# A change to a kernel

A Trainium2 kernel in Tile. Each change is traced through the code before it is run; then its result is given, and at the end why.

## The inputs

From the reference program:

~~~python
D_MODEL = 1024
BATCH = 1
SEQ = 512
DEPTH = 1
N_MEM = 256
MEM_HEADS = 4
MEM_HEAD_DIM = 128
MEM_WIDTH = MEM_HEADS * MEM_HEAD_DIM
D_RNN = 3 * D_MODEL // 4
LRU_BLOCK = 64
N_LRU_BLOCKS = D_RNN // LRU_BLOCK
CONV_WIDTH = 4
LRU_C = 8.0
DIL_GROUPS = ((128, 1), (512, 4), (2048, 16))
N_DIL_GROUPS = len(DIL_GROUPS)
HEADS_PER_GROUP = 4
DIL_HEAD_DIM = 64
N_DIL_HEADS = N_DIL_GROUPS * HEADS_PER_GROUP
DIL_QKV_WIDTH = 3 * N_DIL_HEADS * DIL_HEAD_DIM
DIL_OUT_WIDTH = HEADS_PER_GROUP * DIL_HEAD_DIM
NUM_BUCKETS = 32
MAX_DISTANCE = 2048
N_BRANCHES = 3
D_FF = 4 * D_MODEL
EPS = 1e-6
NEG = -1e30
SPLITS = (D_RNN, 2 * D_RNN, 2 * D_RNN + DIL_QKV_WIDTH, 2 * D_RNN + DIL_QKV_WIDTH + MEM_WIDTH)
D_IN = 2 * D_RNN + DIL_QKV_WIDTH + MEM_WIDTH + N_BRANCHES * D_MODEL
kernel_name = "hybrid_rglru_dilated_attn_memxattn_block"
_drawn_inputs = setup_inputs
def setup_inputs(seed: int = 0) -> dict:
    key = jax.random.key(seed)
    ks = jax.random.split(key, 24)
    f32 = jnp.float32
    def nrm(k, shape, fan_in):
        return jax.random.normal(k, shape, f32) * (fan_in ** -0.5)
    def gain(k, n):
        return 1.0 + 0.05 * jax.random.normal(k, (n,), f32)
    u = jax.random.uniform(ks[11], (D_RNN,), f32, 0.9, 0.999)
    sig = u ** (1.0 / LRU_C)
    lam = jnp.log(sig) - jnp.log1p(-sig)
    return {
        "x": jax.random.normal(ks[0], (BATCH, SEQ, D_MODEL), f32),
        "mem": jax.random.normal(ks[1], (BATCH, N_MEM, D_MODEL), f32),
        "g_mix": gain(ks[2], D_MODEL),
        "w_in": nrm(ks[3], (D_MODEL, D_IN), D_MODEL),
        "b_gate": 0.01 * jax.random.normal(ks[4], (N_BRANCHES * D_MODEL,), f32),
        "conv_w": nrm(ks[5], (CONV_WIDTH, D_RNN), CONV_WIDTH),
        "conv_b": 0.01 * jax.random.normal(ks[6], (D_RNN,), f32),
        "w_rg_a": nrm(ks[7], (N_LRU_BLOCKS, LRU_BLOCK, LRU_BLOCK), LRU_BLOCK),
        "b_rg_a": 0.01 * jax.random.normal(ks[8], (D_RNN,), f32),
        "w_rg_x": nrm(ks[9], (N_LRU_BLOCKS, LRU_BLOCK, LRU_BLOCK), LRU_BLOCK),
        "b_rg_x": 0.01 * jax.random.normal(ks[10], (D_RNN,), f32),
        "lru_lambda": lam,
        "w_lru_out": nrm(ks[12], (D_RNN, D_MODEL), D_RNN),
        "rel_bias": 0.1 * jax.random.normal(ks[13], (NUM_BUCKETS, N_DIL_HEADS), f32),
        "w_dil_out": nrm(ks[14], (DIL_OUT_WIDTH, D_MODEL), DIL_OUT_WIDTH),
        "g_mem": gain(ks[15], D_MODEL),
        "w_mem_kv": nrm(ks[16], (D_MODEL, 2 * MEM_WIDTH), D_MODEL),
        "w_mem_out": nrm(ks[17], (MEM_WIDTH, D_MODEL), MEM_WIDTH),
        "w_out": nrm(ks[18], (D_MODEL, D_MODEL), D_MODEL),
        "g_mlp": gain(ks[19], D_MODEL),
        "w_mlp_in": nrm(ks[20], (D_MODEL, D_FF), D_MODEL),
        "w_mlp_out": nrm(ks[21], (D_FF, D_MODEL), D_FF),
        "g_final": gain(ks[22], D_MODEL),
    }
def setup_inputs(seed=0):
    import zlib
    import numpy as np
    out = dict(_drawn_inputs(seed))
    spreads = {}
    factors = {'g_mix': 2.949,
     'b_gate': 23.781,
     'conv_b': 3.254,
     'b_rg_a': 64.0,
     'b_rg_x': 57.903,
     'rel_bias': 6.605,
     'g_mem': 8.0,
     'g_mlp': 4.768}
    for name, (base, spread) in spreads.items():
        noise = np.random.default_rng([zlib.crc32(name.encode()), seed]).standard_normal(out[name].shape)
        drawn = base * np.exp(spread * noise) if base else spread * noise
        out[name] = __import__('jax').numpy.asarray(drawn.astype(out[name].dtype))
    for name, factor in factors.items():
        out[name] = (out[name] * factor).astype(out[name].dtype)
    return out
~~~

## The kernel

This version passes the check below. Parts that the changes do not touch are left out, as marked.

~~~python
import math
from contextlib import ExitStack
import numpy as np
import concourse.bass as bass
import concourse.tile as tile
from concourse import mybir
from concourse._compat import with_exitstack
from concourse.masks import make_identity
F32 = mybir.dt.float32
F32R = mybir.dt.float32r
AF = mybir.ActivationFunctionType
ALU = mybir.AluOpType
AX = mybir.AxisListType
P = 128
S = 512
D = 1024
KT = D // P
NT = S // P
D_RNN = 768
NC_LRU = D_RNN // P
D_FF = 4096
N_MEM = 256
HPG = 4
HD = 64
EPS = 1e-6
NEG = -1e30
O_LRU = 0
O_GELU = D_RNN
O_Q = 2 * D_RNN
O_K = O_Q + 768
O_V = O_K + 768
O_QM = O_V + 768
O_G = O_QM + 512
NUM_BUCKETS = 32
MAX_DISTANCE = 2048
def _bucket(dist):
    max_exact = NUM_BUCKETS // 2
    df = np.maximum(dist, 1).astype(np.float32)
    large = max_exact + (np.log(df / np.float32(max_exact)) / np.float32(math.log(MAX_DISTANCE / max_exact))
                         * np.float32(NUM_BUCKETS - max_exact)).astype(np.int32)
    large = np.minimum(large, NUM_BUCKETS - 1)
    return np.where(dist < max_exact, dist, large)
# ... lines 43 to 62 left out
def _head_select():
    s = np.zeros((HPG, 2, P), np.float32)
    for hp in range(2):
        for p in range(P):
            s[2 * hp + p // HD, hp, p] = 1.0
    return s
class _Engine:
    def __init__(self, tc, eng):
        self.tc, self.eng, self.pin = tc, eng, False
    def __getattr__(self, name):
        fn = getattr(self.eng, name)
        def call(*a, **k):
            r = fn(*a, **k)
            if self.pin:
                self.tc.keep_in_program_order(r)
            return r
        return call
class _Interleave:
    def __init__(self):
        self.t = 0.0
        self.side = []
    def add(self, gen, delay=0.0):
        self.side.append([self.t + delay, gen])
    def _poll(self):
        again = True
        while again:
            again = False
            for e in list(self.side):
                if e[0] <= self.t:
                    again = True
                    try:
                        e[0] = self.t + next(e[1])
                    except StopIteration:
                        self.side.remove(e)
    def tick(self, us):
        self.t += us
        self._poll()
    def until(self, done):
        while not done():
            self.t = max(self.t, min(e[0] for e in self.side))
            self._poll()
    def drain(self):
        self.until(lambda: not self.side)
@with_exitstack
def hybrid_block(ctx: ExitStack, tc: tile.TileContext, x, mem, g_mix, w_in, b_gate, conv_w, conv_b,
# ... lines 108 to 110 left out
    V, A, G = (_Engine(tc, e) for e in (nc.vector, nc.scalar, nc.gpsimd))
    PE = nc.tensor
    sch = _Interleave()
    cst = ctx.enter_context(tc.tile_pool(name="cst", bufs=1))
    big = ctx.enter_context(tc.tile_pool(name="big", bufs=1))
    sm = ctx.enter_context(tc.tile_pool(name="sm", bufs=1, side="right"))
    sm.tile([P, 40], F32, name="pad")
    wp = ctx.enter_context(tc.tile_pool(name="wp", bufs=1, side="right"))
    mid_ctx = ctx.enter_context(ExitStack())
    mid = mid_ctx.enter_context(tc.tile_pool(name="mid", bufs=1))
    pp = ctx.enter_context(tc.tile_pool(name="pp", bufs=8, space=bass.MemoryType.PSUM))
    dp = ctx.enter_context(tc.tile_pool(name="dp", bufs=1, space=bass.MemoryType.DRAM))
    def psum():
        return pp.tile([P, 512], F32, name="ps", tag="ps")
    def f(t):
        return t.bitcast(F32)
    def split_w(src, n1, n2, lo_eng=None):
        hi = wp.tile([P, n1, n2], F32R, name="whi", tag="whi", bufs=4)
        A.activation(hi, src, AF.Copy)
        lo = wp.tile([P, n1, n2], F32R, name="wlo", tag="wlo", bufs=4)
        (lo_eng or V).tensor_sub(lo, src, f(hi))
        return hi, lo
    def raw_tile(n1, n2):
        return wp.tile([P, n1, n2], F32, name="raw", tag="raw", bufs=2)
    def cols(w, c0, n, k0=0, nk=None):
        nk = (w.shape[0] // P) if nk is None else nk
        return w[k0 * P:(k0 + nk) * P, c0:c0 + n].rearrange("(k p) n -> p k n", p=P)
    def slab(parts):
        raw = raw_tile(KT, 256)
        if parts[0][0] is parts[1][0] and parts[0][1] + P == parts[1][1]:
            nc.sync.dma_start(raw, cols(parts[0][0], parts[0][1], 256))
        else:
            for i, (w, c0) in enumerate(parts):
                nc.sync.dma_start(raw[:, :, i * P:(i + 1) * P], cols(w, c0, P))
        return [split_w(raw[:, :, i * P:(i + 1) * P], KT, P) for i in range(len(parts))]
    def mm3(ps, w, act, nk, k0=0, us=0.648):
        whi, wlo = w
        for k in range(nk):
            ah, al = act(k)
            PE.matmul(ps, whi[:, k0 + k, :], ah, start=k == 0, stop=False)
            PE.matmul(ps, whi[:, k0 + k, :], al, start=False, stop=False)
            PE.matmul(ps, wlo[:, k0 + k, :], ah, start=False, stop=k == nk - 1)
            if k % 2 == 1 and k < nk - 1:
                sch.tick(2 * us)
    ident = cst.tile([P, P], F32, name="ident")
    make_identity(nc, ident)
    nhalf = cst.tile([P, 1], F32, name="nhalf")
    V.memset(nhalf, -0.5)
    hT = (big.tile([P, KT, S], F32R, name="hT_hi", tag="hT_hi"),
          big.tile([P, KT, S], F32R, name="hT_lo", tag="hT_lo"))
    def rstd(xt, sq, tag):
        ss = sm.tile([P, 1], F32, name="ss", tag="ss" + tag, bufs=2)
        A.activation(sq, xt, AF.Square, accum_out=ss)
        return rstd_of(ss, tag)
    def rstd_of(ss, tag):
        ms = sm.tile([P, 1], F32, name="ms", tag="ms" + tag, bufs=2)
        V.tensor_scalar(ms, ss, 1.0 / D, EPS, op0=ALU.mult, op1=ALU.add)
        rs = sm.tile([P, 1], F32, name="rs", tag="rs" + tag, bufs=2)
        G.tensor_tensor(rs, ms, nhalf, op=ALU.pow)
        return rs
    def norm(xt, hn, gb, tag):
        rs = rstd(xt, hn, tag)
        V.scalar_tensor_tensor(hn, xt, rs, gb, op0=ALU.mult, op1=ALU.mult)
    def transp(hn, dst, t):
        for half in range(2):
            ps = psum()
            for k in range(4):
                c = half * 4 + k
                PE.transpose(ps[:, k * P:(k + 1) * P], hn[:, c * P:(c + 1) * P], ident)
            pv = ps.rearrange("p (k n) -> p k n", k=4)
            hv = dst[0][:, half * 4:half * 4 + 4, t * P:(t + 1) * P]
            A.activation(hv, pv, AF.Copy)
            V.tensor_sub(dst[1][:, half * 4:half * 4 + 4, t * P:(t + 1) * P], pv, f(hv))
    def bcast(dst, g):
        nc.sync.dma_start(dst, bass.AP(tensor=g.tensor, offset=g.offset, ap=[[0, P], [1, D]]))
    def half_proj(items, act, evac, mid):
        pss = [psum() for _ in items]
        for half in range(2):
            sl = slice(half * 256, half * 256 + 256)
            for ps, (whi, wlo) in zip(pss, items):
                for k in range(KT):
                    ah, al = act[0][:, k, sl], act[1][:, k, sl]
                    PE.matmul(ps[:, sl], whi[:, k, :], ah, start=k == 0, stop=False)
                    PE.matmul(ps[:, sl], whi[:, k, :], al, start=False, stop=False)
            for ps, (whi, wlo) in zip(pss, items):
                for k in range(KT):
                    PE.matmul(ps[:, sl], wlo[:, k, :], act[0][:, k, sl], start=False, stop=k == KT - 1)
            if half == 0:
                mid()
        for i, ps in enumerate(pss):
            evac(i, ps)
    xr = x.rearrange("o (t p) d -> p (o t) d", p=P)
    vec = cst.tile([P, 72], F32, name="vec")
    vh = cst.tile([P, 72], F32, name="vh")
    hs = cst.tile([HPG, 2, P], F32R, name="hs")
    T0 = mid.tile([P, HPG, 256], F32, name="T0")
    T12 = mid.tile([P, HPG, 2, P], F32, name="T12")
    st_ctx = ctx.enter_context(ExitStack())
    st = st_ctx.enter_context(tc.tile_pool(name="start", bufs=1))
    xs = [st.tile([P, D], F32, name=f"x{t}") for t in range(NT)]
    gb = st.tile([P, D], F32, name="gb")
# ... lines 212 to 222 left out
    V.pin = A.pin = G.pin = True
    hns = [st.tile([P, D], F32, name="hn", bufs=2) for t in range(2)]
    rs = [rstd(xs[t], hns[t], "x") for t in range(2)]
    for t in range(2):
        V.scalar_tensor_tensor(hns[t], xs[t], rs[t], gb, op0=ALU.mult, op1=ALU.mult)
# ... lines 228 to 231 left out
    hns += [st.tile([P, D], F32, name="hn", bufs=2) for t in range(2)]
# ... lines 233 to 235 left out
    V.scalar_tensor_tensor(hns[3], xs[3], rs3, gb, op0=ALU.mult, op1=ALU.mult)
    vrow = st.tile([72, P], F32, name="vrow")
# ... lines 238 to 241 left out
    oh = st.tile([NUM_BUCKETS + 1, 3, 384], F32, name="oh")
    nc.sync.dma_start(oh, onehot)
    rb = st.tile([NUM_BUCKETS + 1, 12], F32, name="rb")
    V.memset(rb, NEG)
    nc.sync.dma_start(rb[0:NUM_BUCKETS], rel_bias)
    hsr = st.tile([HPG, 2, P], F32, name="hsr")
    nc.sync.dma_start(hsr, headsel)
    def hmov(k):
        return hT[0][:, k, :], hT[1][:, k, :]
    ylru = {}
    lpool = {}
    def t512(name, bufs=1, dt=F32):
        return lpool["p"].tile([P, S], dt, name=name, bufs=bufs)
    def lru_x(c, px):
        xl = lpool["p"].tile([P, 640], F32, name="xl", bufs=2)[:, 0:S + 3]
# ... lines 257 to 268 left out
    def lru_gelu(c, pg):
        gl = t512("gl", 3)
        A.activation(gl, pg, AF.Copy)
        u = t512("u")
        A.activation(u, gl, AF.Square)
        V.tensor_scalar(u, u, 0.044715, 1.0, op0=ALU.mult, op1=ALU.add)
        V.tensor_mul(u, u, gl)
        A.activation(u, u, AF.Tanh, scale=math.sqrt(2.0 / math.pi))
        V.scalar_tensor_tensor(gl, u, 1.0, gl, op0=ALU.add, op1=ALU.mult)
        return gl
# ... lines 279 to 287 left out
        A.activation(tt, pr, AF.Tanh, bias=vh[:, 30 + c:31 + c], scale=0.5)
        ti = t512("ti")
        A.activation(ti, pi, AF.Tanh, bias=vh[:, 36 + c:37 + c], scale=0.5)
        V.scalar_tensor_tensor(xc, ti, 1.0, xc, op0=ALU.add, op1=ALU.mult)
        rc = t512("rc", 1)
        A.activation(rc, tt, AF.Exp, bias=nsp[:, c:c + 1], scale=nsp[:, c:c + 1])
        A.activation(tt, tt, AF.Tanh, bias=sp2[:, c:c + 1], scale=sp2[:, c:c + 1])
        return tt, ti, rc
    def lru_scan(c, tt, e_, rc, bx, gl):
        V.tensor_scalar(rc, rc, 0.5, 0.5, op0=ALU.mult, op1=ALU.add)
        V.scalar_tensor_tensor(e_, tt, 1.0, rc, op0=ALU.add, op1=ALU.mult)
        V.scalar_tensor_tensor(rc, e_, 2.0, rc, op0=ALU.subtract, op1=ALU.mult, reverse0=True)
        sq = t512("sq", 1)
        A.activation(sq, tt, AF.Sqrt)
        V.scalar_tensor_tensor(tt, tt, 1.0, rc, op0=ALU.subtract, op1=ALU.mult, reverse0=True)
        V.tensor_mul(sq, sq, rc)
        V.tensor_mul(sq, sq, bx)
        V.tensor_tensor_scan(rc, tt, sq, 0.0, op0=ALU.mult, op1=ALU.add)
        V.scalar_tensor_tensor(gl, gl, 0.5, rc, op0=ALU.mult, op1=ALU.mult)
        y = big.tile([P, 2, S], F32R, name="y", tag="y4", bufs=6)
# ... lines 308 to 311 left out
    def start_rest():
        for t in (2, 3):
            transp(hns[t], hT, t)
    def small_consts():
        ps = psum()
        PE.transpose(ps[:, 0:72], vrow, ident[:72, :72])
        V.tensor_copy(vec, ps[:, 0:72])
        V.tensor_scalar(vh, vec, 0.5, None, op0=ALU.mult)
        bvec = st.tile([HPG, 3, 384], F32, name="bvec")
# ... lines 321 to 326 left out
        bd = dp.tile([HPG, 3, 384], F32, name="bd")
        G.dma_start(bd, bvec)
        bw = dp.tile([P, n_], F32, name="bw")
# ... lines 330 to 333 left out
    first = {}
    half_proj(first_w, hT, lambda i, ps: first.__setitem__(i, ps), start_rest)
    small_consts()
    V.pin = A.pin = G.pin = False
    st_ctx.close()
    sp2 = cst.tile([P, NC_LRU], F32, name="sp2")
    nsp = cst.tile([P, NC_LRU], F32, name="nsp")
    lam = vec[:, 42:48]
    def tiny(name):
        return sm.tile([P, NC_LRU], F32, name=name)
# ... lines 344 to 346 left out
        V.tensor_tensor(ab, ng, lam, op=ALU.max)
        A.activation(ee, ab, AF.Exp, scale=-1.0)
        V.tensor_scalar(zz, ee, 2.0, None, op0=ALU.add)
# ... lines 350 to 357 left out
        V.tensor_scalar(ng, ng, 0.0, 2.0, op0=ALU.max, op1=ALU.mult)
        V.scalar_tensor_tensor(sp2, acc, 4.0, ng, op0=ALU.mult, op1=ALU.add)
        V.tensor_scalar(nsp, sp2, -2.0, None, op0=ALU.mult)
    lru_ctx = ctx.enter_context(ExitStack())
    lpool["p"] = lru_ctx.enter_context(tc.tile_pool(name="lru", bufs=1))
    def lru_side(c, s_, gl):
        yield 14.0
        g_ = lru_gate(c, *s_, rg_hi, rg_lo)
        yield 0.5
        lru_scan(c, *g_, s_[0], gl)
# ... lines 368 to 390 left out
    rg_hi = lpool["p"].tile([P, 2 * NC_LRU, P], F32R, name="rg_hi")
    rg_lo = lpool["p"].tile([P, 2 * NC_LRU, P], F32R, name="rg_lo")
    A.activation(rg_hi, rg_raw, AF.Copy)
    V.tensor_sub(rg_lo, rg_raw, f(rg_hi))
    def q2k(name, dt=F32):
        return mid.tile([P, S], dt, name=name, tag="q", bufs=12)
# ... lines 397 to 412 left out
    def v_proj(g):
        vt = mid.tile([P, 4, 256], F32, name="vt", tag="V", bufs=4)
        raw = raw_tile(KT, 256)
        nc.sync.dma_start(raw, cols(w_in, O_V + g * 256, 256))
        ws = [split_w(raw[:, i * 4:(i + 1) * 4, :], 4, 256) for i in range(2)]
# ... lines 418 to 430 left out
        vd = dp.tile([S, 256], F32, name=f"vd{g}")
        G.dma_start(vd.rearrange("(t p) d -> p t d", p=P), vt)
        vr = mid.tile([P, 4, 256], F32, name="vr", tag="V", bufs=4)
        G.dma_start(vr, vd.rearrange("(i r) d -> i r d", r=4))
        return vr
    def vtile(name):
        return mid.tile([P, D], F32, name=name, tag="V", bufs=4)
# ... lines 438 to 445 left out
        V.scalar_tensor_tensor(mn[t], mn[t], mrs[t], gbmem, op0=ALU.mult, op1=ALU.mult)
    q0 = qk_proj(0, "q")
    lru_in(1)
    k0 = qk_proj(0, "k")
# ... lines 450 to 460 left out
    ap_ = at_ctx.enter_context(tc.tile_pool(name="att", bufs=1))
    def pr_tile(shape, name="pr"):
        return ap_.tile(shape, F32, name=name, tag="pr", bufs=3)
    def pT_tile(shape, name="pT", dt=F32):
        return ap_.tile(shape, dt, name=name, tag="pT", bufs=4)
    mT = (ap_.tile([P, KT, N_MEM], F32R, name="mT_hi", tag="mT_hi"),
          ap_.tile([P, KT, N_MEM], F32R, name="mT_lo", tag="mT_lo"))
    def mem_T():
        for t in range(2):
            transp(mn[t], mT, t)
            sch.t += 0.9
            yield 1.5
    def softmax_stats(sc, mz, i):
        V.tensor_reduce(mz[:, 0, i, :], sc, axis=AX.X, op=ALU.max)
        nm = sm.tile([P, HPG], F32, name="nm", tag="nm", bufs=3)
        V.tensor_scalar(nm, mz[:, 0, i, :], -1.0, None, op0=ALU.mult)
        for h in range(HPG):
            A.activation(sc[:, h, :], sc[:, h, :], AF.Exp, bias=nm[:, h:h + 1],
                         accum_out=mz[:, 1, i, h:h + 1])
    def hrow(tl, h, sl):
        e = h % 2
        return tl[h // 2][e * HD:(e + 1) * HD, sl]
    def p_T(groups):
        res = []
        for i, four in enumerate(groups):
            ps = psum()
            for j, s_ in enumerate(four):
                PE.transpose(ps[:, j * P:(j + 1) * P], s_, ident)
            t_ = pT_tile([P, 4, P])
            pv = ps.rearrange("p (j n) -> p j n", j=4)
            if i % 2:
                V.tensor_copy(t_, pv)
            else:
                A.activation(t_, pv, AF.Copy)
            res.append(t_)
            sch.t += 0.45
        return res
    mzA = sm.tile([P, 2, 4, HPG], F32, name="mzA")
    mzB = sm.tile([P, 2, 4, HPG], F32, name="mzB")
    oAs, oBs = [], []
    def scores_a(b):
        pr = pr_tile([P, HPG, 256])
        j0 = 0 if b else P
        pvs = [psum().rearrange("p (h n) -> p h n", h=2) for _ in range(2)]
        for h in range(HPG):
            PE.matmul(pvs[h % 2][:, h // 2, j0:], hrow(q0, h, slice(b * P, (b + 1) * P)),
                      hrow(k0, h, slice((b - 1) * P + j0, (b + 1) * P)), start=True, stop=True)
        for e in range(2):
            V.tensor_add(pr[:, e::2, j0:], pvs[e][:, :, j0:], T0[:, e::2, j0:])
        softmax_stats(pr[:, :, j0:], mzA, b)
        sch.t += 1.7
        return pr
    def av_out(dst, view, terms):
        ps = psum()
        for h in range(HPG):
            for i, (pt, vv) in enumerate(terms):
                PE.matmul(ps[(h % 2) * HD:(h % 2 + 1) * HD, (h // 2) * P:(h // 2 + 1) * P],
                          vv[:, h * HD:(h + 1) * HD], pt[:, h, :], start=i == 0, stop=i == len(terms) - 1)
        for hp in range(2):
            A.activation(view(dst[hp]), ps[:, hp * P:(hp + 1) * P], AF.Copy)
        sch.t += 1.0 * len(terms)
    def side_a():
        for hp in range(2):
            oAs.append(q2k("oA"))
        pr = scores_a(0)
        yield 2.0
        for b in range(4):
            nxt = scores_a(b + 1) if b < 3 else None
            yield 4.0
            halves = (1,) if b == 0 else (0, 1)
            pts = p_T([[pr[:, h, hf * P:(hf + 1) * P] for h in range(HPG)] for hf in halves])
            yield 3.0
            av_out(oAs, lambda t_: t_[:, b * P:(b + 1) * P],
                   [(pts[i], v0[:, b - 1 + hf, :]) for i, hf in enumerate(halves)])
            pr = nxt
            yield 1.0
    def scores_b(r):
        pr = pr_tile([P, HPG, 2, P])
        sl = slice(r * P, (r + 1) * P)
        pvs = [psum().rearrange("p (h g n) -> p h g n", h=2, g=2) for _ in range(2)]
        for g, (qq, kk) in enumerate(((q1, k1), (q2, k2))):
            for h in range(HPG):
                PE.matmul(pvs[h % 2][:, h // 2, g, :], hrow(qq, h, sl), hrow(kk, h, sl), start=True, stop=True)
        for e in range(2):
            V.tensor_add(pr[:, e::2], pvs[e], T12[:, e::2])
        softmax_stats(pr.rearrange("p h g n -> p h (g n)"), mzB, r)
        sch.t += 1.7
        return pr
    def stats_T(mz, permute):
        st_ = pr_tile([HPG, 2, S], "stT")
        for w in range(2):
            ps = psum()
            for i in range(4):
                PE.transpose(ps[0:HPG, i * P:(i + 1) * P], mz[:, w, i, :], ident)
            if permute:
                V.tensor_copy(st_[:, w].rearrange("p (i r) -> p r i", r=4),
                              ps[0:HPG].rearrange("p (r i) -> p r i", r=4))
            else:
                V.tensor_copy(st_[:, w], ps[0:HPG])
        sch.t += 0.9
        return st_
    odil = {}
    def side_b():
        for hp in range(2):
            oBs.append(q2k("oB"))
        pr = scores_b(0)
        yield 2.0
        for r in range(4):
            nxt = scores_b(r + 1) if r < 3 else None
            yield 4.0
            pts = p_T([[pr[:, h, g, :] for h in range(HPG)] for g in range(2)])
            yield 3.0
            av_out(oBs, lambda t_: t_.rearrange("p (i r) -> p r i", r=4)[:, r, :],
                   [(pts[0], v1[:, r, :]), (pts[1], v2[:, r, :])])
            pr = nxt
            yield 1.0
        sA = stats_T(mzA, False)
        sB = stats_T(mzB, True)
        M = pT_tile([HPG, S], "M")
        V.tensor_tensor(M, sA[:, 0], sB[:, 0], op=ALU.max)
        for s_ in (sA, sB):
            V.tensor_sub(s_[:, 0], s_[:, 0], M)
            A.activation(s_[:, 0], s_[:, 0], AF.Exp)
            V.tensor_mul(s_[:, 1], s_[:, 1], s_[:, 0])
        V.tensor_add(M, sA[:, 1], sB[:, 1])
        V.reciprocal(M, M)
        cf = []
        for s_ in (sA, sB):
            V.tensor_mul(s_[:, 0], s_[:, 0], M)
            ch, cl = pT_tile([HPG, S], "cfh", F32R), pT_tile([HPG, S], "cfl", F32R)
            A.activation(ch, s_[:, 0], AF.Copy)
            V.tensor_sub(cl, s_[:, 0], f(ch))
            cf.append((ch, cl))
        yield 15.0
        for hp in range(2):
            for (ch, cl), o_ in zip(cf, (oAs[hp], oBs[hp])):
                ps = psum()
                PE.matmul(ps, hs[:, hp, :], ch, start=True, stop=False)
                PE.matmul(ps, hs[:, hp, :], cl, start=False, stop=True)
# ... lines 600 to 607 left out
    def side_all():
        yield from mem_T()
        yield from side_a()
        while "b" not in have:
            yield 1.0
        yield from side_b()
        while "m" not in have:
            yield 1.0
        yield from side_mem()
    sch.add(side_all(), 6.0)
    k2 = qk_proj(2, "k")
    v1 = v_proj(1)
    v2 = v_proj(2)
    have.add("b")
    km = []
    for s_ in range(2):
        for w in slab([(w_mem_kv, s_ * 256), (w_mem_kv, s_ * 256 + P)]):
            ps = psum()
            mm3(ps[:, 0:N_MEM], w, lambda k: (mT[0][:, k, :], mT[1][:, k, :]), KT, us=0.324)
            t_ = ap_.tile([P, 2, N_MEM], F32R, name="km", bufs=4)
            A.activation(t_[:, 0], ps[:, 0:N_MEM], AF.Copy)
            V.tensor_sub(t_[:, 1], ps[:, 0:N_MEM], f(t_[:, 0]))
            km.append(t_)
            sch.tick(0.65)
    vps = [psum(), psum()]
    for kh in range(2):
        raw = raw_tile(4, 512)
        nc.sync.dma_start(raw, cols(w_mem_kv, 512, 512, kh * 4, 4))
        for kk in range(2):
            hi, lo = split_w(raw[:, kk * 2:kk * 2 + 2, :], 2, 512)
            for j in range(2):
                k = kh * 4 + kk * 2 + j
                for mc in range(2):
                    ah, al = (mT[i][:, k, mc * P:(mc + 1) * P] for i in range(2))
                    PE.matmul(vps[mc], ah, hi[:, j, :], start=k == 0, stop=False)
                    PE.matmul(vps[mc], ah, lo[:, j, :], start=False, stop=False)
                    PE.matmul(vps[mc], al, hi[:, j, :], start=False, stop=k == KT - 1)
                sch.tick(1.3)
    vm = []
    for mc in range(2):
        t_ = ap_.tile([P, 2, 512], F32R, name="vm", bufs=2)
        A.activation(t_[:, 0], vps[mc], AF.Copy)
        V.tensor_sub(t_[:, 1], vps[mc], f(t_[:, 0]))
        vm.append(t_)
    qmh = ap_.tile([P, 4, S], F32R, name="qmh", tag="mT_hi")
    qml = ap_.tile([P, 4, S], F32R, name="qml", tag="mT_lo")
    for s_ in range(2):
        for e, w in enumerate(slab([(w_in, O_QM + s_ * 256), (w_in, O_QM + s_ * 256 + P)])):
            ps = psum()
            mm3(ps, w, hmov, KT)
            A.activation(qmh[:, 2 * s_ + e], ps, AF.Copy)
            V.tensor_sub(qml[:, 2 * s_ + e], ps, f(qmh[:, 2 * s_ + e]))
            sch.tick(1.3)
    omem = {}
    mscale = 1.0 / math.sqrt(128.0)
    def mem_scores(h):
        pr = pr_tile([P, NT, N_MEM], "prm")
        mx = sm.tile([P, NT], F32, name="mx", bufs=2)
        zz = sm.tile([P, NT], F32, name="zm", bufs=2)
        for th in range(2):
            ps = psum().rearrange("p (t n) -> p t n", t=2)
            for i in range(2):
                t = 2 * th + i
                sl = slice(t * P, (t + 1) * P)
                PE.matmul(ps[:, i, :], qmh[:, h, sl], km[h][:, 0], start=True, stop=False)
                PE.matmul(ps[:, i, :], qmh[:, h, sl], km[h][:, 1], start=False, stop=False)
                PE.matmul(ps[:, i, :], qml[:, h, sl], km[h][:, 0], start=False, stop=True)
            m_ = mx[:, 2 * th:2 * th + 2]
            V.tensor_reduce(m_, ps, axis=AX.X, op=ALU.max)
            V.tensor_scalar(m_, m_, -mscale, None, op0=ALU.mult)
            for i in range(2):
                t = 2 * th + i
                A.activation(pr[:, t, :], ps[:, i, :], AF.Exp, bias=mx[:, t:t + 1], scale=mscale,
                             accum_out=zz[:, t:t + 1])
        V.reciprocal(zz, zz)
        for t in range(NT):
            V.tensor_scalar(pr[:, t, :], pr[:, t, :], zz[:, t:t + 1], None, op0=ALU.mult)
        sch.t += 1.8
        return pr
    def side_mem():
        pr = mem_scores(0)
        yield 2.0
        for h in range(4):
            nxt = mem_scores(h + 1) if h < 3 else None
            yield 4.0
            pts = []
            for mc in range(2):
                ps = psum()
                for t in range(NT):
                    PE.transpose(ps[:, t * P:(t + 1) * P], pr[:, t, mc * P:(mc + 1) * P], ident)
                th, tl = pT_tile([P, S], "pTh", F32R), pT_tile([P, S], "pTl", F32R)
                A.activation(th, ps, AF.Copy)
                V.tensor_sub(tl, ps, f(th))
                pts.append((th, tl))
                sch.t += 0.45
            yield 3.5
            ps = psum()
            for mc in range(2):
                hsl = slice(h * P, (h + 1) * P)
                PE.matmul(ps, vm[mc][:, 0, hsl], pts[mc][0], start=mc == 0, stop=False)
                PE.matmul(ps, vm[mc][:, 0, hsl], pts[mc][1], start=False, stop=False)
# ... lines 709 to 713 left out
            omem[h] = (oh_, ol_)
            pr = nxt
            yield 1.0
    have.add("m")
    branches = (ylru, odil, omem)
    merged = {}
    def pair_m():
        return mid.tile([P, 2, S], F32, name="m", tag="V", bufs=4)
    def pair_gate(c2, b):
        tg = mid.tile([P, 2, S], F32, name="tg", tag="V", bufs=4)
        for e, w in enumerate(slab([(w_in, O_G + b * D + c2 * 256), (w_in, O_G + b * D + c2 * 256 + P)])):
            c = 2 * c2 + e
            ps = psum()
            mm3(ps, w, hmov, KT)
            A.activation(tg[:, e], ps, AF.Tanh, bias=vh[:, 48 + 8 * b + c:49 + 8 * b + c], scale=0.5)
            sch.tick(1.3)
        return tg
    def pair_y(c2, b, w, k0, n, tg, m):
        if b == 1:
            sch.until(lambda: len(odil) == 2)
        for e in range(2):
            ps = psum()
            mm3(ps, w[e], lambda k: branches[b][k], n, k0=k0)
            if b == 0:
                V.scalar_tensor_tensor(m[:, e], tg[:, e], 1.0, ps, op0=ALU.add, op1=ALU.mult)
            else:
                V.scalar_tensor_tensor(tg[:, e], tg[:, e], 1.0, ps, op0=ALU.add, op1=ALU.mult)
                V.tensor_add(m[:, e], m[:, e], tg[:, e])
            sch.tick(1.3)
    def w_branch(c2):
        raw = raw_tile(KT, 256)
        nc.sync.dma_start(raw[:, 0:6], cols(w_lru_out, c2 * 256, 256))
        nc.sync.dma_start(raw[:, 6:8], cols(w_dil_out, c2 * 256, 256))
        return [split_w(raw[:, :, e * P:(e + 1) * P], KT, P) for e in range(2)]
    def w_mem(c2):
        raw = raw_tile(4, 256)
        nc.sync.dma_start(raw, cols(w_mem_out, c2 * 256, 256))
        return [split_w(raw[:, :, e * P:(e + 1) * P], 4, P) for e in range(2)]
    def pair_lru_dil(c2):
        m = pair_m()
        tg0 = pair_gate(c2, 0)
        tg1 = pair_gate(c2, 1)
        w = w_branch(c2)
        pair_y(c2, 0, w, 0, 6, tg0, m)
        pair_y(c2, 1, w, 6, 2, tg1, m)
        return m
    def pair_mem(c2, m, act_tile):
        tg = pair_gate(c2, 2)
        pair_y(c2, 2, w_mem(c2), 0, 4, tg, m)
        for e in range(2):
            t_ = act_tile("mrg")
            A.activation(t_[:, 0], m[:, e], AF.Copy, scale=0.5)
            V.scalar_tensor_tensor(t_[:, 1], m[:, e], 0.5, f(t_[:, 0]), op0=ALU.mult, op1=ALU.subtract)
            merged[2 * c2 + e] = (t_[:, 0], t_[:, 1])
# ... lines 768 to 771 left out
    ep = ctx.enter_context(tc.tile_pool(name="ep", bufs=1, side="right"))
    mg_ctx = ctx.enter_context(ExitStack())
    mg = mg_ctx.enter_context(tc.tile_pool(name="mg", bufs=1, side="right"))
    def act_tile(name):
        return mg.tile([P, 2, S], F32R, name=name, bufs=8)
    pair_mem(0, m0, act_tile)
    pair_mem(1, m1, act_tile)
    for c2 in (2, 3):
        pair_mem(c2, pair_lru_dil(c2), act_tile)
    x2 = {}
    gbm = ep.tile([P, D], F32, name="gbmlp", tag="gain")
    bcast(gbm, g_mlp)
    hmT = []
    def out_w(w, nh, k0):
        ws = []
        for kh in range(2):
            raw = raw_tile(4, 512)
            nc.sync.dma_start(raw, cols(w, nh * 512, 512, k0 + kh * 4, 4))
            ws += [split_w(raw[:, kk * 2:kk * 2 + 2, :], 2, 512) for kk in range(2)]
        return ws
    def out_step(ps, ws, act, t, k, c0=0, c1=512):
        hi, lo = (w[:, :, c0:c1] for w in ws[k // 2])
        ah, al = act[k]
        sl = slice(t * P, (t + 1) * P)
        PE.matmul(ps, ah[:, sl], hi[:, k % 2, :], start=k == 0, stop=False)
        PE.matmul(ps, ah[:, sl], lo[:, k % 2, :], start=False, stop=False)
        PE.matmul(ps, al[:, sl], hi[:, k % 2, :], start=False, stop=k == KT - 1)
    def x2_add(t, nh, ps):
        v = x2[t][:, nh * 512:(nh + 1) * 512]
        V.tensor_add(v, v, ps)
    for t in range(NT):
        x2[t] = big.tile([P, D], F32, name="x2", tag="y4", bufs=6)
        nc.sync.dma_start(x2[t], xr[:, t])
    ws = out_w(w_out, 0, 0)
    acc = [psum() for _ in range(NT)]
    for k in range(KT):
        for t in range(NT):
            out_step(acc[t], ws, merged, t, k)
    for t in range(NT):
        x2_add(t, 0, acc[t])
    ws = out_w(w_out, 1, 0)
    hn = {}
    for t in range(NT):
        ps = psum()
        for k in range(KT):
            out_step(ps, ws, merged, t, k)
        x2_add(t, 1, ps)
        hn[t] = ep.tile([P, D], F32, name="hnx", bufs=2)
        norm(x2[t], hn[t], gbm, "h")
        if t == 0:
            hmT = (big.tile([P, KT, S], F32R, name="hmT_hi", tag="hT_hi"),
                   big.tile([P, KT, S], F32R, name="hmT_lo", tag="hT_lo"))
        else:
            transp(hn[t - 1], hmT, t - 1)
    mid_ctx.close()
    mg_ctx.close()
    ml = ctx.enter_context(tc.tile_pool(name="ml", bufs=1, reuse_waits="tile"))
    def hmmov(k):
        return hmT[0][:, k, :], hmT[1][:, k, :]
    outr = out.rearrange("o (t p) d -> p (o t) d", p=P)
    gbf = ep.tile([P, D], F32, name="gbf", tag="gain")
    bcast(gbf, g_final)
    class Product7:
        def __init__(self, w, k0):
            self.w, self.k0, self.b, self.n = w, k0, {}, 0
        def load(self, kh, nh):
            b = self.b[kh, nh] = ml.tile([P, 4, 512], F32, name="wq", tag=f"wq{kh}{nh}")
            nc.sync.dma_start(b, cols(self.w, nh * 512, 512, self.k0 + kh * 4, 4))
        def stationary(self, src):
            i, self.n = self.n, self.n + 1
            def tl(name):
                if i % 3 == 2:
                    return big.tile([P, 4, 256], F32R, name=name, tag="y4", bufs=6)
                return ml.tile([P, 4, 256], F32R, name=name, tag="s", bufs=4)
            hi, lo = tl("shi"), tl("slo")
            A.activation(hi, src, AF.Copy)
            V.tensor_sub(lo, src, f(hi))
            return hi, lo
        def moving(self, src):
            return [split_w(src[:, 2 * i:2 * i + 2, :], 2, 512) for i in range(2)]
        def sums(self):
            return ml.tile([P, 4, 256], F32, name="u", bufs=2)
        def prep(self, p, sq):
            b11 = self.b[0, 0]
            a11, a21 = (sq[0][:, :, h * 256:(h + 1) * 256] for h in range(2))
            if p == 1:
                return self.stationary(a11), self.moving(b11)
            b12, b21, b22 = (self.b[k] for k in ((0, 1), (1, 0), (1, 1)))
            a12, a22 = (sq[1][:, :, h * 256:(h + 1) * 256] for h in range(2))
            if p == 5:
                self.u = self.sums()
                V.tensor_sub(self.u, a21, a22)
                V.tensor_add(b11, b11, b12)
                return self.stationary(self.u), self.moving(b11)
            if p == 6:
                u, self.u = self.u, self.sums()
                V.tensor_sub(self.u, u, a11)
                V.tensor_add(b11, b11, b22)
                return self.stationary(self.u), self.moving(b11)
            if p == 7:
                V.tensor_sub(a11, a11, a21)
                V.tensor_add(b12, b12, b22)
                return self.stationary(a11), self.moving(b12)
            if p == 4:
                V.tensor_add(b11, b11, b21)
                return self.stationary(a22), self.moving(b11)
            if p == 3:
                V.tensor_add(self.u, self.u, a12)
                return self.stationary(self.u), self.moving(b22)
            return self.stationary(a12), self.moving(b21)
        STEPS = ((1, "x", True, (0, 0), 1), (5, "z", True, (1, 1), 1), (6, "x", False, (0, 1), -1),
                 (7, "x", False, (1, 1), -1), (4, "x", False, (1, 0), 1), (3, "z", False, (0, 1), 1),
                 (2, "y", True, (0, 0), 1))
        def run(self, first, sq, done, free):
            ps = {}
            cur = first
            for n, (p, bank, opens, (th, nh), sign) in enumerate(self.STEPS):
                nxt = self.prep(self.STEPS[n + 1][0], sq) if n < 6 else None
                if n < 6:
                    free(self.STEPS[n + 1][0])
                (ah, al), ws = cur
                for e in range(2):
                    t = 2 * th + e
                    if opens:
                        ps[bank, e] = psum()
                    for c0, c1 in ((0, 512),) if n < 6 or e == 0 or done is None else ((0, 256), (256, 512)):
                        o = ps[bank, e][:, c0:c1]
                        for k in range(4):
                            hi, lo = (w[:, k % 2, c0:c1] for w in ws[k // 2])
                            sl = slice(e * P, (e + 1) * P)
                            more = {"skip_group_check": not opens}
                            PE.matmul(o, ah[:, k, sl], hi, start=opens and k == 0, stop=False, **more)
                            PE.matmul(o, ah[:, k, sl], lo, start=False, stop=False, **more)
                            PE.matmul(o, al[:, k, sl], hi, start=False, stop=k == 3, **more)
                        v = x2[t][:, nh * 512 + c0:nh * 512 + c1]
                        (V.tensor_add if sign > 0 else V.tensor_sub)(v, v, o)
                        if done is not None and p in (2, 3, 7, 4):
                            done(t, nh, c0, c1)
                cur = nxt
                yield
    ss0 = {}
    def final(t, nh, c0, c1):
        v = x2[t][:, nh * 512 + c0:nh * 512 + c1]
        if t not in ss0:
            ss0[t] = sm.tile([P, 1], F32, name=f"ss0_{t}")
            jk = ep.tile([P, 512], F32, name="jk", tag="hnx", bufs=2)
            A.activation(jk, v, AF.Square, accum_out=ss0[t])
            V.tensor_scalar(ss0[t], ss0[t], 1.0 / D, EPS, op0=ALU.mult, op1=ALU.add)
            G.tensor_tensor(v, v, gbf[:, nh * 512:(nh + 1) * 512], op=ALU.mult)
            return
        if c0 == 0:
            outs[t] = ep.tile([P, D], F32, name="hnx", bufs=2)
        o_ = outs[t]
        s1 = sm.tile([P, 1], F32, name="s1", bufs=4)
        A.activation(o_[:, nh * 512 + c0:nh * 512 + c1], v, AF.Square, accum_out=s1)
        V.scalar_tensor_tensor(ss0[t], s1, 1.0 / D, ss0[t], op0=ALU.mult, op1=ALU.add)
        if c1 < 512:
            return
        rs = sm.tile([P, 1], F32, name="rsf", bufs=2)
        G.tensor_tensor(rs, ss0[t], nhalf, op=ALU.pow)
        f0, l0 = (1 - nh) * 512, nh * 512
        A.activation(o_[:, f0:f0 + 512], x2[t][:, f0:f0 + 512], AF.Copy, scale=rs)
        nc.sync.dma_start(outr[:, t, f0:f0 + 512], o_[:, f0:f0 + 512])
        V.scalar_tensor_tensor(o_[:, l0:l0 + 512], x2[t][:, l0:l0 + 512], rs, gbf[:, l0:l0 + 512],
                               op0=ALU.mult, op1=ALU.mult)
        nc.sync.dma_start(outr[:, t, l0:l0 + 512], o_[:, l0:l0 + 512])
    outs = {}
    sqs = [[] for _ in range(4)]
    prods = [Product7(w_mlp_out, q * 8) for q in range(4)]
    firsts = {}
    FREE = {7: (0, 1), 4: (0, 0), 3: (1, 1), 2: (1, 0)}
    def mlp_in(q):
        sq = sqs[q]
        def mlp_evac(n, ps):
            if n % 4 == 0:
                sq.append(ml.tile([P, 4, S], F32, name="sq", bufs=4))
            v = sq[n // 4][:, n % 4, :]
            A.activation(v, ps, AF.Relu)
            V.tensor_mul(v, v, v)
        for s_ in range(4):
            c0 = q * 1024 + s_ * 256
            ws = slab([(w_mlp_in, c0), (w_mlp_in, c0 + P)])
            if q == 0 and s_ == 0:
                half_proj(ws, hmT, mlp_evac, lambda: transp(hn[3], hmT, 3))
                yield
                yield
                continue
            for e, w in enumerate(ws):
                ps = psum()
                mm3(ps, w, hmmov, KT)
                mlp_evac(2 * s_ + e, ps)
                if (s_, e) == (2, 1):
                    firsts[q] = prods[q].prep(1, sq)
                yield
    for n, _ in enumerate(mlp_in(0)):
        if n in (1, 3, 4, 5):
            prods[0].load(*((0, 0), (0, 1), (1, 1), (1, 0))[(1, 3, 4, 5).index(n)])
    for q in range(4):
        ins = mlp_in(q + 1) if q < 3 else iter(())
        def free(p):
            if q < 3 and p in FREE:
                prods[q + 1].load(*FREE[p])
        for _ in prods[q].run(firsts[q], sqs[q], final if q == 3 else None, free):
            next(ins, None)
        next(ins, None)
_INS = ["x", "mem", "g_mix", "w_in", "b_gate", "conv_w", "conv_b", "w_rg_a", "b_rg_a", "w_rg_x", "b_rg_x",
        "lru_lambda", "w_lru_out", "rel_bias", "w_dil_out", "g_mem", "w_mem_kv", "w_mem_out", "w_out",
        "g_mlp", "w_mlp_in", "w_mlp_out", "g_final"]
_OUTS = [((1, 512, 1024), "float32")]
def kernel(**inputs):
    import concourse.bacc as _bacc
    from concourse.bass_utils import run_bass_kernel_spmd as _run
    nc = _bacc.Bacc("TRN2", target_bir_lowering=False, num_devices=1)
    arrays, args = {}, []
    consts = {"onehot": _bucket_onehots(), "headsel": _head_select()}
    for name in _INS + list(consts):
        a = np.ascontiguousarray(consts[name] if name in consts else inputs[name])
        arrays[f"in_{name}_dram"] = a
        args.append(nc.dram_tensor(f"in_{name}_dram", a.shape, mybir.dt.from_np(a.dtype), kind="ExternalInput").ap())
    for i, (shape, dtype) in enumerate(_OUTS):
        dt = mybir.dt.from_np(np.dtype(dtype))
        args.append(nc.dram_tensor(f"out_{i}_dram", shape, dt, kind="ExternalOutput").ap())
    with tile.TileContext(nc) as tc:
        hybrid_block(tc, *args)
    r = _run(nc, [arrays], core_ids=[0])
    return r.results[0]["out_0_dram"]
~~~

## The check

Each version is built for the chip and then run in the instruction-level simulator with its race detector on. The run must end, and the outputs must be finite and agree with the reference within bounds. A version can fail by a data race, a semaphore race, a deadlock, NaN or inf, wrong values, a read of memory that it has not written, or a refusal by the build. The simulator fills memory that was never written with NaN and refuses most reads of bytes that still belong to an earlier tile. Tile gives a tile its slot at its first write; tiles of one tag take their slots in the order in which the code first writes them, while other ready work may be reordered; a deadlock over slots is found when the kernel is built. The race detector takes semaphore waits and drains, with what follows from them, as order. Queue order serves between TensorE's matmuls and transposes, except in the row-tile case below; on another engine it does not order a compute instruction's write after an earlier compute instruction's read, whatever the distance. It also counts as data races, when nothing orders them, two engines on one PSUM bank and 32-partition quadrant, reads included; two matmuls from different row tiles of one tiling mode into one bank and quadrant; and two Pool instructions in which different Q7 cores both read or both write the same 16 partitions, the cores being counted from each operand's start partition. A wait on an engine's compute instruction covers its earlier compute instructions. Most reads of SBUF or PSUM bytes last written under another tensor's name are refused, padding included.

## Change 1, to the kernel above

~~~diff
--- before.py
+++ after.py
@@ -833,7 +833,7 @@
     bcast(gbf, g_final)
     class Product7:
         def __init__(self, w, k0):
-            self.w, self.k0, self.b, self.n = w, k0, {}, 0
+            self.w, self.k0, self.b, self.ps, self.n = w, k0, {}, {}, 0
         def load(self, kh, nh):
             b = self.b[kh, nh] = ml.tile([P, 4, 512], F32, name="wq", tag=f"wq{kh}{nh}")
             nc.sync.dma_start(b, cols(self.w, nh * 512, 512, self.k0 + kh * 4, 4))
@@ -847,68 +847,87 @@
             A.activation(hi, src, AF.Copy)
             V.tensor_sub(lo, src, f(hi))
             return hi, lo
-        def moving(self, src):
-            return [split_w(src[:, 2 * i:2 * i + 2, :], 2, 512) for i in range(2)]
         def sums(self):
             return ml.tile([P, 4, 256], F32, name="u", bufs=2)
         def prep(self, p, sq):
             b11 = self.b[0, 0]
             a11, a21 = (sq[0][:, :, h * 256:(h + 1) * 256] for h in range(2))
             if p == 1:
-                return self.stationary(a11), self.moving(b11)
+                self.stat = self.stationary(a11)
+                return b11
             b12, b21, b22 = (self.b[k] for k in ((0, 1), (1, 0), (1, 1)))
             a12, a22 = (sq[1][:, :, h * 256:(h + 1) * 256] for h in range(2))
             if p == 5:
                 self.u = self.sums()
                 V.tensor_sub(self.u, a21, a22)
                 V.tensor_add(b11, b11, b12)
-                return self.stationary(self.u), self.moving(b11)
-            if p == 6:
+                act, w = self.u, b11
+            elif p == 6:
                 u, self.u = self.u, self.sums()
                 V.tensor_sub(self.u, u, a11)
                 V.tensor_add(b11, b11, b22)
-                return self.stationary(self.u), self.moving(b11)
-            if p == 7:
+                act, w = self.u, b11
+            elif p == 7:
                 V.tensor_sub(a11, a11, a21)
                 V.tensor_add(b12, b12, b22)
-                return self.stationary(a11), self.moving(b12)
-            if p == 4:
+                act, w = a11, b12
+            elif p == 4:
                 V.tensor_add(b11, b11, b21)
-                return self.stationary(a22), self.moving(b11)
-            if p == 3:
+                act, w = a22, b11
+            elif p == 3:
                 V.tensor_add(self.u, self.u, a12)
-                return self.stationary(self.u), self.moving(b22)
-            return self.stationary(a12), self.moving(b21)
+                act, w = self.u, b22
+            else:
+                act, w = a12, b21
+            self.stat = self.stationary(act)
+            return w
         STEPS = ((1, "x", True, (0, 0), 1), (5, "z", True, (1, 1), 1), (6, "x", False, (0, 1), -1),
                  (7, "x", False, (1, 1), -1), (4, "x", False, (1, 0), 1), (3, "z", False, (0, 1), 1),
                  (2, "y", True, (0, 0), 1))
-        def run(self, first, sq, done, free):
-            ps = {}
-            cur = first
-            for n, (p, bank, opens, (th, nh), sign) in enumerate(self.STEPS):
-                nxt = self.prep(self.STEPS[n + 1][0], sq) if n < 6 else None
-                if n < 6:
-                    free(self.STEPS[n + 1][0])
-                (ah, al), ws = cur
+        def parts(self, n, sq, done, free):
+            p, bank, opens, (th, nh), sign = self.STEPS[n]
+            last = n == 6 and done is not None
+            now = {}
+            def split(kh):
+                if kh == 0:
+                    now["w"] = self.prep(p, sq)
+                    now["a"] = self.stat
+                now[kh] = split_w(now["w"][:, 2 * kh:2 * kh + 2, :], 2, 512)
+                if kh == 1:
+                    free(p)
+            def mult(e, kh, c0, c1):
+                (ah, al), (whi, wlo) = now["a"], now[kh]
+                o = self.ps[bank, e][:, c0:c1]
+                sl = slice(e * P, (e + 1) * P)
+                for kk in range(2):
+                    k = 2 * kh + kk
+                    hi, lo = whi[:, kk, c0:c1], wlo[:, kk, c0:c1]
+                    more = {"skip_group_check": not opens}
+                    PE.matmul(o, ah[:, k, sl], hi, start=opens and k == 0, stop=False, **more)
+                    PE.matmul(o, ah[:, k, sl], lo, start=False, stop=False, **more)
+                    PE.matmul(o, al[:, k, sl], hi, start=False, stop=k == 3, **more)
+            def add(e, c0=0, c1=512):
+                t = 2 * th + e
+                v = x2[t][:, nh * 512 + c0:nh * 512 + c1]
+                (V.tensor_add if sign > 0 else V.tensor_sub)(v, v, self.ps[bank, e][:, c0:c1])
+                if done is not None and p in (2, 3, 7, 4):
+                    done(t, nh, c0, c1)
+            def multiply(kh):
+                if kh == 0 and opens:
+                    for e in range(2):
+                        self.ps[bank, e] = psum()
+                if last:
+                    if kh == 1:
+                        for e, c0, c1 in ((0, 0, 512), (1, 0, 256), (1, 256, 512)):
+                            mult(e, 0, c0, c1)
+                            mult(e, 1, c0, c1)
+                            add(e, c0, c1)
+                    return
                 for e in range(2):
-                    t = 2 * th + e
-                    if opens:
-                        ps[bank, e] = psum()
-                    for c0, c1 in ((0, 512),) if n < 6 or e == 0 or done is None else ((0, 256), (256, 512)):
-                        o = ps[bank, e][:, c0:c1]
-                        for k in range(4):
-                            hi, lo = (w[:, k % 2, c0:c1] for w in ws[k // 2])
-                            sl = slice(e * P, (e + 1) * P)
-                            more = {"skip_group_check": not opens}
-                            PE.matmul(o, ah[:, k, sl], hi, start=opens and k == 0, stop=False, **more)
-                            PE.matmul(o, ah[:, k, sl], lo, start=False, stop=False, **more)
-                            PE.matmul(o, al[:, k, sl], hi, start=False, stop=k == 3, **more)
-                        v = x2[t][:, nh * 512 + c0:nh * 512 + c1]
-                        (V.tensor_add if sign > 0 else V.tensor_sub)(v, v, o)
-                        if done is not None and p in (2, 3, 7, 4):
-                            done(t, nh, c0, c1)
-                cur = nxt
-                yield
+                    mult(e, kh, 0, 512)
+                    if kh == 1:
+                        add(e)
+            return [(lambda kh=kh: split(kh), lambda kh=kh: multiply(kh)) for kh in range(2)]
     ss0 = {}
     def final(t, nh, c0, c1):
         v = x2[t][:, nh * 512 + c0:nh * 512 + c1]
@@ -938,42 +957,58 @@
     outs = {}
     sqs = [[] for _ in range(4)]
     prods = [Product7(w_mlp_out, q * 8) for q in range(4)]
-    firsts = {}
-    FREE = {7: (0, 1), 4: (0, 0), 3: (1, 1), 2: (1, 0)}
-    def mlp_in(q):
-        sq = sqs[q]
-        def mlp_evac(n, ps):
-            if n % 4 == 0:
-                sq.append(ml.tile([P, 4, S], F32, name="sq", bufs=4))
-            v = sq[n // 4][:, n % 4, :]
-            A.activation(v, ps, AF.Relu)
-            V.tensor_mul(v, v, v)
-        for s_ in range(4):
-            c0 = q * 1024 + s_ * 256
-            ws = slab([(w_mlp_in, c0), (w_mlp_in, c0 + P)])
-            if q == 0 and s_ == 0:
-                half_proj(ws, hmT, mlp_evac, lambda: transp(hn[3], hmT, 3))
-                yield
-                yield
-                continue
-            for e, w in enumerate(ws):
-                ps = psum()
-                mm3(ps, w, hmmov, KT)
-                mlp_evac(2 * s_ + e, ps)
-                if (s_, e) == (2, 1):
-                    firsts[q] = prods[q].prep(1, sq)
-                yield
-    for n, _ in enumerate(mlp_in(0)):
-        if n in (1, 3, 4, 5):
-            prods[0].load(*((0, 0), (0, 1), (1, 1), (1, 0))[(1, 3, 4, 5).index(n)])
+    raws = {}
+    def load_in(m):
+        if m < 16:
+            raws[m] = raw_tile(KT, 256)
+            nc.sync.dma_start(raws[m], cols(w_mlp_in, m * 256, 256))
+    def hidden(q, n, ps):
+        if n % 4 == 0:
+            sqs[q].append(ml.tile([P, 4, S], F32, name="sq", bufs=4))
+        v = sqs[q][n // 4][:, n % 4, :]
+        A.activation(v, ps, AF.Relu)
+        V.tensor_mul(v, v, v)
+    def in_part(q, n):
+        now = {}
+        def split():
+            m, e = q * 4 + n // 2, n % 2
+            now["w"] = split_w(raws[m][:, :, e * P:(e + 1) * P], KT, P)
+            if e == 1:
+                load_in(m + 2)
+        def multiply():
+            ps = psum()
+            mm3(ps, now["w"], hmmov, KT)
+            hidden(q, n, ps)
+            if q == 0 and n in (2, 3, 4, 5):
+                prods[0].load(*LOADS[n - 2])
+        return now, split, multiply
+    LOADS = ((0, 0), (0, 1), (1, 1), (1, 0))
+    FREE = dict(zip((4, 7, 3, 2), LOADS))
+    parts = [in_part(0, n)[1:] for n in range(2, 8)]
     for q in range(4):
-        ins = mlp_in(q + 1) if q < 3 else iter(())
-        def free(p):
+        def free(p, q=q):
             if q < 3 and p in FREE:
                 prods[q + 1].load(*FREE[p])
-        for _ in prods[q].run(firsts[q], sqs[q], final if q == 3 else None, free):
-            next(ins, None)
-        next(ins, None)
+        for n in range(8):
+            if n < 7:
+                parts += prods[q].parts(n, sqs[q], final if q == 3 else None, free)
+            if q < 3:
+                parts.append(in_part(q + 1, n)[1:])
+    load_in(0)
+    load_in(1)
+    lead = [in_part(0, n) for n in range(2)]
+    for now, split, _ in lead:
+        split()
+    for split, _ in parts[:2]:
+        split()
+    half_proj([now["w"] for now, _, _ in lead], hmT, lambda n, ps: hidden(0, n, ps),
+              lambda: transp(hn[3], hmT, 3))
+    for split, _ in parts[2:4]:
+        split()
+    for i, (_, multiply) in enumerate(parts):
+        multiply()
+        if i + 4 < len(parts):
+            parts[i + 4][0]()
 _INS = ["x", "mem", "g_mix", "w_in", "b_gate", "conv_w", "conv_b", "w_rg_a", "b_rg_a", "w_rg_x", "b_rg_x",
         "lru_lambda", "w_lru_out", "rel_bias", "w_dil_out", "g_mem", "w_mem_kv", "w_mem_out", "w_out",
         "g_mlp", "w_mlp_in", "w_mlp_out", "g_final"]
~~~

### Trace

1. The hunks in order.
 - `Product7.__init__` gains `self.ps`, a dict of PSUM tiles.
 - `moving` goes. `prep` stores `self.stat` (tags `s`, `y4`) and returns the raw weight block (`wq..`).
 - `run` becomes `parts`. Each step gives two (split, multiply) pairs, kh 0 and 1, each with one `whi`/`wlo` pair.
 - `mlp_in` becomes `load_in` (tag `raw`, 2 slots), `hidden` (tag `sq`, 4 slots) and `in_part` (one `whi`/`wlo` pair, one `ps`).
 - `FREE` is rebuilt from `LOADS`, and `free` is now called after the second split of a step.
 - The driver builds one list `parts` and splits four parts ahead of multiplying.

2. List indices. `parts` starts with in_part(0, 2..7), at 0..5. For q = 0, 1, 2 each n of 0..6 adds split kh0, split kh1 and in_part(q+1, n), and n = 7 adds only in_part(q+1, 7). That is 22 parts per q. q=0 starts at 6, q=1 at 28, q=2 at 50 and q=3 at 72. q=3 adds 14 parts with nothing between them, 72..85. The driver does `multiply()` of i, then `parts[i + 4][0]()`.

3. Do `whi`/`wlo` (4 slots) suffice? Two lead splits and parts 0, 1 fill four. `half_proj` uses the lead pairs, then parts 2, 3 are split. From there split i+4 follows multiply i, so i+1..i+4 are live, which is four. The last step defers kh0 to kh1 (`if last: if kh == 1`), at 84 and 85. No split follows 81, so nothing takes its slot. Shapes [P,8,128] and [P,2,512] both hold 1024 elements.

4. Is `raw` reloaded too early? Lead n=1 has e=1, m=0, so both halves of raws[0] are read before `load_in(2)`. Part 1 (m=1) then loads 3, and part 3 (m=2) loads 4. The final loads stop at `if m < 16`. Every column start is m*256, equal to the old q*1024 + s_*256.

5. Weight blocks. First trip: (0,0) is loaded at multiply 0, (0,1) at 1, (1,1) at 2 and (1,0) at 3. Split 6 follows multiply 2 and reads b11. Split 9, p=5, follows multiply 5, so `b12, b21, b22` all exist. FREE is 4:(0,0), 7:(0,1), 3:(1,1), 2:(1,0). b11 is last used by p=4, b12 by 7, b22 by 3 and b21 by 2, each load coming after split kh1. `def free(p, q=q)` binds q properly.

6. Does `prep` of a later step spoil weights not yet split? Prep for p=5 does `V.tensor_add(b11, b11, b12)` at its kh0 split. In the list that comes after both splits of p=1. Splits run in list order, so the in-place sums have the old sequence.

7. Stationary pairs: i%3 gives s, s, y, s, s, y, s, with two pairs in `s` and one in `y4` beside the four x2 tiles. With in_parts between, split of step n follows in_part n-2, so two pairs are live. In q=3 split of step n (72+2n) follows multiply 72+2(n-2), leaving kh1 of step n-2 still pending and three pairs live. Step 3 needs an `s` slot while step 1 (s) and step 2 (y) live, and step 0's is free. Step 6 needs one while 4 (s) and 5 (y) live, and step 3's is free. No slot cycle arises here.

8. PSUM: x holds two banks from step 0 to 4, z two from step 1 to 5, y two at step 6, in_part one more; at most five or so of eight. `start=opens and k == 0` fires once per bank at kh=0, and kh=1 uses k=2,3 without start, so it accumulates. In the last step e=1 restarts at columns 256..511. The Trainium skill's PSUM page says `first_mm` clears the bits of the whole bank but leaves data, and columns 0..255 are already complete by then, so their sums stand.

9. Is every `sq` element written before `prep` reads it? `hidden(q, n, ps)` writes sqs[q][n // 4][:, n % 4], inside the multiply of in_part(q, n) except for the two lead parts, where `half_proj` calls it. Prep for p=1 reads only a11 in sq[0], n = 0..3. For p=5, `V.tensor_sub(self.u, a21, a22)` reads a22 = sq[1][:, :, 256:512], all four k, hence n = 4..7.
 - q=0: p=5 kh0 is part 9, split after multiply 5, which is in_part(0, 7). Complete.
 - q=1: product start 28, step 1 at 31, split after multiply 27 = in_part(1, 7). Complete.
 - q=2: step 1 at 53, split after multiply 49 = in_part(2, 7). Complete.
 - q=3: no in_part lies between steps 0 and 1, so step 1 is at 74, not 75. Its split comes after multiply 70.

10. What is part 70? q=2 starts at 50; n=6 gives 68, 69 and in_part(3, 6) at 70; n=7 gives in_part(3, 7) at 71. At i=70 the driver multiplies in_part(3, 6), then calls split 74, which runs prep(5, sqs[3]). sqs[3][1][:, 3, :] is written only at i=71, by `A.activation(v, ps, AF.Relu)`. The `tensor_sub` is traced first and reads 256 elements per partition of k=3 that no instruction has written under this tile.

11. Could dependency tracking or reordering repair it? Dependencies follow the order in which code issues accesses. The read precedes the write, so the edge made is write-after-read, and the Relu of part 71 must wait for the read. The tile itself exists, since n=4 (part 64) appended and wrote it, so Python raises no index error. `sq` has 4 slots. sqs[0] and sqs[1] took the first four, sqs[2] took over sqs[0]'s, and sqs[3][1] takes a slot once held by an earlier sq tile. The k=3 bytes were last written under that earlier tile.

12. Remaining places. Splits 72 and 73 (p=1) follow multiplies 68 and 69 and read sq[0], complete since part 61. sqs[3] for p=6 onward is read at split 76 after multiply 72, when part 71 is done. `final` receives the same (t, nh) order as before: p=7, 4, 3, 2. The left-out lines do not touch this region.

13. Weighing. Slots, PSUM groups, weight reloads and closures hold. The fault in steps 9 and 10 is certain on every schedule: the p=5 preparation of the last quarter reads one quarter of a22 before in_part(3, 7) writes it. The bytes still belong to an earlier `sq` tile, so the read should be refused before any wrong value reaches the output. The forecast is a stale or unwritten read.

Verdict before the run: it reads memory that it has not written, or goes out of bounds (chance of passing: 3 in 100).

### Result

The version read memory that it had not written, or went out of bounds.

~~~text
RuntimeError: Attempt to read data for sbuf tensor sq_6181 (id: 736) accessed memory that's potentially conflicting with
  - sq_5087 (line 967, id: 597)
~~~

## Trying a fix

Steps 9 to 11 found this: `sq_6181` (id 736) is `sqs[3][1]`, read by split 74 before multiply 71, and `sq_5087` (line 967, id 597) is the earlier tile in its slot. An empty part after step 0 of q=3 fills the missing place.

~~~diff
--- before.py
+++ after.py
@@ -995,4 +995,6 @@
             if q < 3:
                 parts.append(in_part(q + 1, n)[1:])
+            elif n == 0:
+                parts.append((lambda: None, lambda: None))
     load_in(0)
     load_in(1)
~~~

The p=5 step of q=3 moves to parts 75 and 76, so its `prep` follows multiply 71, which writes the last quarter of `sqs[3][1]`. Quarters 0 to 2 keep their order. The empty part takes no `whi`, `wlo` or PSUM slot, and later stationary pairs only start later. The list ends at 86, still with no split behind the deferred last step. The remaining risk is a fault in the new order that the refused read hid. Chance of passing: 90 in 100.

The patched version passed the check.

The run confirms that the empty part cures the fault: the last Relu and square of `sqs[3][1]` are now traced ahead of p=5's reads, not merely unseen by the check. The patched version was not run on a chip. It gives up one of the four real splits ahead while the empty part is in the window. A look-ahead of three throughout, in `parts[2:4]` and `i + 4`, is another place, untested.

## Why change 1 failed

The check's rule decides it: most reads of bytes last written under another tensor's name are refused, this `tensor_sub`'s among them, and dependencies follow the traced order. Before the change, the loop over `run` drew seven hidden tiles and the last `next(ins, None)` the eighth, ahead of the next quarter's p=5 prep. A chip would give wrong values (not run): the subtraction would take old activations into `self.u` and the output.

The trace in hindsight. The forecast was right, and steps 9 and 10 decided it. Recounted, the starts 6, 28, 50 and 72 and the p=5 places 9, 31, 53 and 74 hold. Three slips, none of which touches the verdict. Step 3 says "No split follows 81"; split 85 follows multiply 81, and none follows 82 or later, so its conclusion stands. Step 8 says `start` "fires once per bank at kh=0"; in the last product of quarter 3, e=1 fires it twice, for columns 0..255 and 256..511, as that step then says itself. Step 12 has splits 72 and 73 both read `sq[0]`; `prep` runs only where `kh == 0`, so split 73 reads only the weight block. The patched version, which leaves the slots, PSUM groups and weight reloads of the change in place, passed, so the doubts closed in steps 3 to 8 hid no second failure in the simulator. No step needed the left-out lines for the fault.

To carry over. When a per-step look-ahead becomes a fixed look-ahead over one flat list, check each quarter's first split that reads the previous stage's last tile, above all where the filler parts stop and the distance shrinks.
